# A change to a kernel

A Trainium2 kernel in raw Bass. Each change is traced through the code before it is run; then its result is given, and at the end why.

## The inputs

From the reference program:

~~~python
D_MODEL = 1024
BATCH = 1
SEQ = 512
DEPTH = 2
PLE_DIM = 256
D_FF = 2816
LN_EPS = 1e-5
RMS_EPS = 1e-6
DEEPNORM_ALPHA = (2 * DEPTH) ** 0.25
DEEPNORM_BETA = (8 * DEPTH) ** -0.25
GDN_HEADS = 8
GDN_DK = 64
GDN_DV = 64
GDN_CONV = 4
GDN_CHUNK = 64
SB_HEADS = 4
SB_DIM = 64
MLA_HEADS = 4
MLA_NOPE = 64
MLA_ROPE = 32
MLA_V = 64
MLA_Q_RANK = 256
MLA_KV_RANK = 128
ROPE_BASE = 10000.0
Q_BLOCK = 128
MIX_WIDTH = GDN_HEADS * GDN_DV + SB_HEADS * SB_DIM + MLA_HEADS * MLA_V
IN_WIDTHS = (
    GDN_HEADS * GDN_DK, GDN_HEADS * GDN_DK, GDN_HEADS * GDN_DV,
    GDN_HEADS * GDN_DV,
    GDN_HEADS, GDN_HEADS,
    SB_HEADS * SB_DIM, SB_HEADS * SB_DIM, SB_HEADS * SB_DIM,
    MLA_Q_RANK,
    MLA_KV_RANK + MLA_ROPE,
)
IN_TOTAL = int(sum(IN_WIDTHS))
IN_SPLITS = tuple(int(s) for s in np.cumsum(IN_WIDTHS)[:-1])
GDN_CONV_CH = 2 * GDN_HEADS * GDN_DK + GDN_HEADS * GDN_DV
DEPTH_2 = 1
CHUNK = 64
N_ATTN_HEADS = 8
HEAD_DIM = 64
D_ATTN = N_ATTN_HEADS * HEAD_DIM
def setup_inputs(seed=0):
    out = dict(first_inputs(seed))
    for name, value in second_inputs(seed + 1).items():
        if name != "x":
            out[name + "_2"] = value
    return out
def setup_inputs(seed=0):
    import zlib
    import numpy as np
    out = dict(_drawn_inputs(seed))
    spreads = {}
    factors = {'gdn_norm_w': 7.338,
     'mla_q_norm_w': 8.0,
     'mla_kv_norm_w': 8.0,
     'ffn1_post_g_2': 3.201,
     'lru_conv_b_2': 4.494,
     'lru_b_a_2': 64.0,
     'lru_b_i_2': 37.313,
     'attn_out_g_2': 8.425,
     'lru_out_g_2': 9.827,
     'ffn2_pre_g_2': 3.063,
     'ffn2_post_g_2': 4.179}
    for name, (base, spread) in spreads.items():
        noise = np.random.default_rng([zlib.crc32(name.encode()), seed]).standard_normal(out[name].shape)
        drawn = base * np.exp(spread * noise) if base else spread * noise
        out[name] = __import__('jax').numpy.asarray(drawn.astype(out[name].dtype))
    for name, factor in factors.items():
        out[name] = (out[name] * factor).astype(out[name].dtype)
    return out
~~~

## The kernel

This version passes the check below. Parts that the changes do not touch are left out, as marked.

~~~python
import itertools
import math
from contextlib import ExitStack, contextmanager
import concourse.bass as bass
import numpy as np
from concourse import mybir
F32 = mybir.dt.float32
F32R = mybir.dt.float32r
I32 = mybir.dt.int32
ALU = mybir.AluOpType
ACT = mybir.ActivationFunctionType
AX_X = mybir.AxisListType.X
P = 128
S = 512
NT = S // P
D = 1024
KD = D // P
DEPTH = 2
D_FF = 2816
KF = D_FF // P
KF_BLOCK = KF // 2
PLE = 256
KP = PLE // P
ALPHA = float((2 * DEPTH) ** 0.25)
LN_EPS = 1e-5
RMS_EPS = 1e-6
SLOTS = 4
HALVES = 2
GH, GD = 8, 64
GC = GH * GD // P
CHUNK = 64
CONV = 4
SBH, SBD = 4, 64
MH, NOPE, ROPE, MV = 4, 64, 32, 64
MQ = NOPE + ROPE
Q_RANK, KV_RANK = 256, 128
NOPE_ROWS = [slice(h % 2 * NOPE, (h % 2 + 1) * NOPE) for h in range(MH)]
ROPED_ROWS, FREE_ROWS = [64, 32, 96, 0], [96, 0, 64, 32]
AH, HD = 8, 64
D_ATTN = AH * HD
IH, ID = 8, 64
D_LRU = D - D_ATTN
LC = D_LRU // P
TOPK = min(256, S // 4)
BUCKETS = 32
LRU_C = 8.0
N_MOD = 9
BIG = 1.0e30
EXP_LN = "natural_log_exp_and_others"
CONSTS = ["ident", "ones", "minus_ones", "ones64", "half0", "half1", "incl64", "strict64", "before", "sum_after",
          "causal", "rotate"]
COMPACT = ["c_eye", "c_incl", "c_lv1", "c_lv2", "c_lv4", "c_lv8", "c_lv16", "c_lv32"]
def square_constants():
    a, b = np.arange(P)[:, None], np.arange(P)[None, :]
    same = a // CHUNK == b // CHUNK
    c = {
        "ident": a == b,
        "ones": np.ones((P, P)),
        "minus_ones": -np.ones((P, P)),
        "ones64": same,
        "half0": (a < CHUNK) & (b >= 0),
        "half1": (a >= CHUNK) & (b >= 0),
        "incl64": same & (a <= b),
        "strict64": same & (a > b),
        "before": a < b,
        "sum_after": -1.0 * (a >= b),
        "causal": np.where(b <= a, 0.0, -BIG),
    }
    j, i = np.arange(P)[:, None] % CHUNK, np.arange(CHUNK)[None, :]
    c["c_eye"], c["c_incl"] = j == i, j <= i
    for s in (1, 2, 4, 8, 16, 32):
        c[f"c_lv{s}"] = -1.0 * ((j // (2 * s) == i // (2 * s)) & (j % (2 * s) < s) & (i % (2 * s) >= s))
    rot = np.zeros((P, P))
    for at in range(0, P, ROPE):
        for m in range(ROPE // 2):
            rot[at + ROPE // 2 + m, at + m] = -1.0
            rot[at + m, at + ROPE // 2 + m] = 1.0
    c["rotate"] = rot
    return np.concatenate([np.asarray(c[n], np.float32) for n in CONSTS + COMPACT], axis=1)
def repeat(ap, axis, n):
    wide = ap.unsqueeze(axis)
    shape = list(wide.shape)
    shape[axis] = n
    return wide.broadcast_to(shape)
# ... lines 85 to 98 stand in the diff
        size = max(KD, KF_BLOCK) * P
        self.raw = sb("w_raw", [P, SLOTS, size], F32)
        self.high = sb("w_high", [P, HALVES, size], F32R)
        self.low = sb("w_low", [P, HALVES, size], F32R)
        sem = lambda n: ctx.enter_context(nc.semaphore(n))
        self.landed = [sem(f"w_landed{j}") for j in range(SLOTS)]
        self.rounded = sem("w_rounded")
        self.split = sem("w_split")
        self.used = sem("w_used")
        self.blocks, self.first = [], 0
        self.n_loaded = self.n_rounded = self.n_split = 0
    def begin(self, blocks):
        self.blocks = blocks
    def claim(self, count):
        self.first += count
        return self.first - count
    def load_upto(self, sp, g):
        while self.n_loaded <= min(g, len(self.blocks) - 1):
            n, (source, kt) = self.n_loaded, self.blocks[self.n_loaded]
            at_least(sp, self.split, n - SLOTS + 1)
            sp.dma_start(self.raw[:, n % SLOTS, :kt * P], source).then_inc(self.landed[n % SLOTS], 16)
            self.n_loaded += 1
    def round_upto(self, act, g):
        while self.n_rounded <= min(g, len(self.blocks) - 1):
            n, cols = self.n_rounded, self.blocks[self.n_rounded][1] * P
            act.wait_ge(self.landed[n % SLOTS], 16 * (n // SLOTS + 1))
            at_least(act, self.used, n - HALVES + 1)
            act.activation(self.high[:, n % HALVES, :cols], self.raw[:, n % SLOTS, :cols], ACT.Copy).then_inc(self.rounded, 1)
            self.n_rounded += 1
    def split_upto(self, dve, g):
        while self.n_split <= min(g, len(self.blocks) - 1):
            n, cols = self.n_split, self.blocks[self.n_split][1] * P
            dve.wait_ge(self.rounded, n + 1)
            dve.tensor_tensor(self.low[:, n % HALVES, :cols], self.raw[:, n % SLOTS, :cols],
                              self.high[:, n % HALVES, :cols].bitcast(F32), ALU.subtract).then_inc(self.split, 1)
            self.n_split += 1
    def multiply(self, pe, g, out, x_high, x_low, start, stop, k0=0, ready=None, part=None, order=None):
        kt = self.blocks[g][1]
        order = order or range(kt)
        places = range(kt) if part is None else part
        pe.wait_ge(self.split, g + 1)
        for place in places:
            k = order[place]
            if ready is not None:
                pe.wait_ge(ready, k0 + place + 1)
            w_high, w_low = (w[:, g % HALVES, k * P:(k + 1) * P] for w in (self.high, self.low))
            pe.matmul(out, w_high, x_high[:, k0 + k, :], start=start and place == 0, stop=False)
            pe.matmul(out, w_high, x_low[:, k0 + k, :], start=False, stop=False)
            mm = pe.matmul(out, w_low, x_high[:, k0 + k, :], start=False, stop=stop and place == kt - 1)
        if places[-1] == kt - 1:
            mm.then_inc(self.used, 1)
    def multiply_share(self, pe, g, at, out, x_high, x_low, k, chunks):
        pe.wait_ge(self.split, g + 1)
        w_high, w_low = (w[:, g % HALVES, at * P:(at + 1) * P] for w in (self.high, self.low))
        pe.matmul(out, w_high, x_high[:, k, :], start=k == 0, stop=False)
        pe.matmul(out, w_high, x_low[:, k, :], start=False, stop=False)
        mm = pe.matmul(out, w_low, x_high[:, k, :], start=False, stop=k == chunks - 1)
        if at == self.blocks[g][1] - 1:
            mm.then_inc(self.used, 1)
class Turner:
    names = ["turned", "turned_taken"]
    def __init__(self, nc, ctx, name):
        self.feat = ctx.enter_context(nc.sbuf_tensor(f"{name}_feat", [P, 2, S], F32))
        self.bank = ctx.enter_context(nc.psum_tensor(f"{name}_turned", [P, NT, P], F32))
    def signals(self, turned, turned_taken):
        self.turned, self.turned_taken = turned, turned_taken
    def tensor(self, pe, k, ident):
        at_least(pe, self.turned_taken, k)
        for t in range(NT):
            mm = pe.transpose(self.bank[:, t, :], self.feat[:, k % 2, t * P:(t + 1) * P], ident)
        mm.then_inc(self.turned, 1)
    def keep(self, act, k, bank):
        at_least(act, self.turned, k - 1)
        return act.activation(self.feat[:, k % 2, :], bank, ACT.Copy)
    def take(self, act, k, out, cols, scale=1.0):
        act.wait_ge(self.turned, k + 1)
        act.activation(out, self.bank[:, :, 0:cols], ACT.Copy, scale=scale).then_inc(self.turned_taken, 1)
def split_high(act, rounded, x_high, x, chunks):
    for k in range(chunks):
        act.activation(x_high[:, k, :], x[:, k, :], ACT.Copy).then_inc(rounded, 1)
# ... lines 179 to 182 left out
class Counted:
    def __init__(self, eng, sem):
        self.eng, self.sem, self.n = eng, sem, 0
# ... lines 186 to 189 left out
class SplitHalves:
    names = ["x_rounded", "x_ready"]
    def __init__(self, x):
        self.x = x
# ... lines 194 to 203 left out
class NormHalves:
# ... lines 205 to 207 left out
    def __init__(self, h, norm, gain, bias):
        self.h, self.rstd, self.mean, self.gain, self.bias = h, norm[:, 0, :], norm[:, 1, :], gain, bias
# ... lines 210 to 243 left out
class ModulatedHalves:
    names = ["x_scaled", "x_shifted", "x_rounded", "x_ready"]
    def __init__(self, x, r, weight, shift, buffers=None):
        self.x, self.r, self.weight, self.shift, self.buffers = x, r, weight, shift, buffers
# ... lines 248 to 273 left out
def feed_forward(nc, ws, name, halves, finish, norm, small=(), modulation=None, ahead=None):
    n_ps = 4
    first = ws.claim(IN_BLOCKS + OUT_BLOCKS)
    blocks = IN_BLOCKS + OUT_BLOCKS
    gate, prod = norm[:, 0, :], norm[:, 1, :]
    with ExitStack() as ctx:
        sb = lambda c, n, k: c.enter_context(nc.sbuf_tensor(f"{name}_{n}", [P, k, S], F32R))
        ps = ahead.product_banks if ahead else []
        ps = ps + [ctx.enter_context(nc.psum_tensor(f"{name}_ps{j}", [P, S], F32)) for j in range(len(ps), n_ps)]
# ... lines 283 to 289 left out
        with ExitStack() as inputs:
# ... lines 291 to 405 left out
class PleAhead:
    names = ["p_landed", "p_rounded", "p_ready"]
    CHUNKS = KD // 2
    def __init__(self, nc, ctx, layer, p):
        self.source = p
        self.banks = [ctx.enter_context(nc.psum_tensor(f"ple_proj{layer}_{j}", [P, S], F32)) for j in range(self.CHUNKS)]
        self.columns, self.origin, self.product_banks = self.banks[0], self.banks[1], self.banks[2:]
# ... lines 413 to 436 left out
class GatedHalves:
    names = ["x_rounded", "x_ready", "g_squared", "g_summed", "g_logged", "g_inverted", "g_gated", "g_normed"]
    ORDER = (*range(GC, KD), *range(GC))
    def __init__(self, m, const):
        self.m, self.const = m, const
# ... lines 442 to 494 left out
class MergeHalves:
    names = ["x_rounded", "x_ready", "m_squared_a", "m_squared_r", "m_summed", "m_logged", "m_inverted", "m_normed"]
    ORDER = tuple(range(KD))
    def __init__(self, m, const):
        self.m, self.const = m, const
# ... lines 500 to 542 left out
def out_proj(nc, ws, name, halves, finish):
    n_ps = 4
    first = ws.claim(KD)
    order = halves.ORDER
    with ExitStack() as ctx:
        x_high, x_low = (ctx.enter_context(nc.sbuf_tensor(f"{name}_x_{n}", [P, KD, S], F32R)) for n in ("high", "low"))
        ps = [ctx.enter_context(nc.psum_tensor(f"{name}_ps{j}", [P, S], F32)) for j in range(n_ps)]
# ... lines 550 to 598 left out
class LayerNorm:
# ... lines 600 to 602 left out
    def __init__(self, h, factor, norm, const, early, moved_first, last_added, origin_after, parts_after, squares_at, p_origin=None):
        self.p_origin = p_origin
        self.h, self.factor, self.rstd, self.mean = h, factor, norm[:, 0, :], norm[:, 1, :]
        self.ones, self.eps = const["ones"], const["ln_eps"]
        self.early, self.moved_first, self.last_added = early, moved_first, last_added
        self.origin_after, self.parts_after, self.squares_at = origin_after, parts_after, squares_at
# ... lines 609 to 613 left out
    def allocate(self, nc, ctx, name):
# ... lines 615 to 617 left out
        bank = lambda n: ctx.enter_context(nc.psum_tensor(f"{name}_{n}", [P, S], F32))
# ... lines 619 to 726 left out
def ple(nc, ws, name, halves, h, p_dram, early):
    first = ws.claim(KD + 1)
# ... lines 729 to 731 left out
    with ExitStack() as ctx:
        sb = lambda n, s, d=F32: ctx.enter_context(nc.sbuf_tensor(f"{name}_{n}", s, d))
        proj = early + [ctx.enter_context(nc.psum_tensor(f"{name}_proj", [P, S], F32))]
        ps = [ctx.enter_context(nc.psum_tensor(f"{name}_ps{j}", [P, S], F32)) for j in range(n_ps)]
# ... lines 736 to 796 left out
CONVS = 3 * GC
class StickBreaking:
# ... lines 799 to 802 left out
    def __init__(self, nc, ctx, name, m, const, scratch, w, bank):
        self.m, self.const, self.w, self.po = m, const, w, bank
        self.l1, self.z = scratch[:, 0:2, :], scratch[:, 2:4, :]
        self.soft = ctx.enter_context(nc.sbuf_tensor(f"{name}_soft", [P, 2, NT, S], F32R))
        self.sums_of = ctx.enter_context(nc.sbuf_tensor(f"{name}_sums_of", [P, 2, P], F32R))
        self.pz = [ctx.enter_context(nc.psum_tensor(f"{name}_z{j}", [P, S], F32)) for j in range(NT)]
# ... lines 809 to 885 left out
                pool.tensor_tensor(diagonal, diagonal.bitcast(F32), repeat(self.const["before"], 1, 2), ALU.mult)\
# ... lines 887 to 891 left out
                pool.tensor_tensor(self.w[:, s, d], self.w[:, s, d], self.const["before"], ALU.mult)\
                    .then_inc(self.w_masked, 1)
def mixer_proj(nc, ws, name, x_high, x_low, halves, m, const):
    n_ps = 3
    first = ws.claim(M1_BLOCKS)
    first_slot = M1_SQK + 2
    last = M1_GDN + CONVS
    lag = StickBreaking.LAG
    assert last - first_slot >= StickBreaking.STEPS + lag
    with ExitStack() as ctx:
        ps = [ctx.enter_context(nc.psum_tensor(f"{name}_ps{j}", [P, S], F32)) for j in range(n_ps)]
# ... lines 903 to 1015 left out
class Modulation:
    names = ["ada_landed", "ada_scaled", "ada_gathered", "ada_summed", "ada_taken"]
    def __init__(self, source, mod, c_silu, ones, layer, part, columns=None):
        self.columns = columns
        self.source, self.mod, self.c_silu, self.ones = source, mod, c_silu, ones
        self.at, self.first = ADA_SHARE * layer + ADA_PART * part, ADA_PART * part
    def allocate(self, nc, ctx, name):
        self.raw = ctx.enter_context(nc.sbuf_tensor(f"{name}_ada_raw", [P, KD * P], F32))
        self.gathered = ctx.enter_context(nc.sbuf_tensor(f"{name}_gathered", [P, 2, P], F32))
        self.columns = self.columns or ctx.enter_context(nc.psum_tensor(f"{name}_columns", [P, S], F32))
# ... lines 1026 to 1051 left out
class DeltaRule:
# ... lines 1053 to 1057 left out
    def __init__(self, nc, ctx, name, m, const):
        sb = lambda n, *s: ctx.enter_context(nc.sbuf_tensor(f"{name}_{n}", [P, *s], F32))
        unit = (NT, 2, CHUNK)
        self.m, self.const = m, const
        self.range, self.weight = (m.spare[:, j, :].rearrange("p (t a f) -> p t a f", t=NT, a=2) for j in range(2))
        self.wide = sb("wide", 2, NT, P)
        self.dec, self.nb, self.x, self.xt, self.y = (sb(n, 2, *unit) for n in ("dec", "nb", "x", "xt", "y"))
        self.lt, self.kv, self.kq = sb("lt", GC, *unit), sb("kv", GC, NT, 2, 2, CHUNK), sb("kq", GC, 2, *unit)
        self.wu = sb("wu", 2, NT, 2, 2, CHUNK)
        self.at, self.b = sb("at", 2, N_CHUNKS, CHUNK), sb("b", 2, N_CHUNKS, CHUNK)
        bank = lambda n: ctx.enter_context(nc.psum_tensor(f"{name}_{n}", [P, S], F32))
        self.py, self.px, self.pxt, self.free = ([bank(f"{n}{j}") for j in range(2)] for n in ("py", "px", "pxt", "free"))
# ... lines 1070 to 1076 left out
    def order(self):
        before = [(step, c) for step in ("exps", "gram", "keys", "values", "fade") for c in range(2)]
        for step, c in before:
            yield step, c, 0
        for group in range(GC // 2):
# ... lines 1082 to 1088 left out
            for c in pairs:
                yield "eye", c, 0
            for lv in range(1, ROUNDS + 1):
                for step in ("y", "z"):
                    for c in pairs:
                        yield step, c, lv
                        if group == 0:
                            yield from next(beside, ())
                    if group:
                        yield from next(beside, ())
            for rest in beside:
                yield from rest
            for step in ("wu", "aq", "b"):
                for c in pairs:
                    yield step, c, 0
            for c in pairs:
                yield "step", c, 1
            if group == GC // 2 - 1:
                for n in range(2, N_CHUNKS - 1):
                    for c in pairs:
                        yield "step", c, n
                for step in ("early", "late", "out"):
                    for c in pairs:
                        yield step, c, 0
# ... lines 1113 to 1442 left out
def gdn_chunks(nc, name, m, const):
    with ExitStack() as ctx:
# ... lines 1445 to 1461 left out
def two_pi_parts():
    parts, rest = [], TWO_PI
    for bits in (9, 11, 24):
        unit = 2.0 ** (math.floor(math.log2(abs(rest))) + 1 - bits)
        part = round(rest / unit) * unit
        parts.append(part)
        rest -= part
    return parts
def rope_tables(nc, name, pos_i, inv_freq, cos, sin, places, others):
    rows = slice(0, P)
    with ExitStack() as ctx:
# ... lines 1473 to 1507 left out
class PairAttention:
# ... lines 1509 to 1512 left out
    def __init__(self, nc, ctx, name, pairs, scale, const, outputs):
        sb = lambda n, *s: ctx.enter_context(nc.sbuf_tensor(f"{name}_{n}", [P, *s], F32))
        bank = lambda n, *s: ctx.enter_context(nc.psum_tensor(f"{name}_{n}", [P, *s], F32))
        self.units = [(g, t) for g in range(pairs) for t in range(NT)]
        self.count, self.pairs, self.scale, self.ident = len(self.units), pairs, scale, const["ident"]
        self.steps = self.count + self.RING
        self.p, self.pt, self.diag = sb("p", self.RING, 2, S), sb("pt", 2, 2, S), sb("diag", self.RING, 2, P)
        self.top, self.shift, self.total, self.inverse = (sb(n, self.RING, 2) for n in ("top", "shift", "total", "inverse"))
        self.ps = [bank(f"s{j}", 2, S) for j in range(2)]
        self.pr, self.po = [bank(f"t{j}", S) for j in range(2)], [bank(f"o{j}", S) for j in range(outputs)]
# ... lines 1523 to 1597 left out
class LatentAttention(PairAttention):
    def __init__(self, nc, ctx, name, m, const):
        PairAttention.__init__(self, nc, ctx, name, MH // 2, float(MQ) ** -0.5, const, 1)
        self.m, self.causal = m, const["causal"]
# ... lines 1602 to 1604 left out
    def masked(self, dve, own, n):
        w, ps = self.width(n), self.ps[n % 2]
        last = ps[:, :, w - P:w]
        own(dve.tensor_tensor(last, last, repeat(self.causal, 1, 2), ALU.add))
# ... lines 1609 to 1615 left out
class LatentPreparation:
    names = ["squared", "summed", "inverted", "normed", "projected", "copied", "rotated", "roped", "shared", "zeroed", "k_done",
             "k_taken", "v_done", "v_taken", "w_landed"]
    def __init__(self, m, const, spare, norms, products, rotations):
        self.m, self.const = m, const
        self.sq, self.rq, self.rkv, self.turned, self.qr = spare[:, 0:3, :], *(spare[:, j, :] for j in range(3, 7))
        self.pn, self.pp, self.pr = norms, products, rotations
# ... lines 1623 to 1729 left out
class DeltaGates:
    names = ["biased", "soft", "g_ready", "plus_one", "sums_done", "exps_ready", "sq_ready", "norm_done", "norm_ready", "normed_qk",
             "copied_gates"]
    def __init__(self, nc, ctx, name, m, const, bank):
        sb = lambda n, *s: ctx.enter_context(nc.sbuf_tensor(f"{name}_{n}", [P, *s], F32))
        self.m, self.const, self.bank = m, const, bank
        self.x, self.na, self.sp, self.ea, self.eb = (sb(n, NT, GH) for n in ("x", "na", "sp", "ea", "eb"))
        self.width = NT * GH
        self.ex, self.sq, self.r = sb("ex", 2 * self.width + N_CHUNKS * GH), m.spare, m.sq
# ... lines 1739 to 1800 left out
def latent_attention(nc, name, m, const, dram):
    with ExitStack() as ctx:
        att = LatentAttention(nc, ctx, name, m, const)
        spare = ctx.enter_context(nc.psum_tensor(f"{name}_norms", [P, S], F32))
# ... lines 1805 to 1861 left out
def first_mixer(nc, ws, name, halves, m, const, dram):
    sb = lambda ctx, n, s, d=F32: ctx.enter_context(nc.sbuf_tensor(f"{name}_{n}", s, d))
    with ExitStack() as small:
        m.sv, m.mq, m.ckv = sb(small, "sv", [P, NT, SBH * SBD]), sb(small, "mq", [P, 2, S]), sb(small, "ckv", [P, S])
        m.kr, m.sq, m.sk = sb(small, "kr", [P, S]), sb(small, "sq", [P, 2, S]), sb(small, "sk", [P, 2, S])
        with ExitStack() as inputs:
            x_high, x_low = sb(inputs, "x_high", [P, KD, S], F32R), sb(inputs, "x_low", [P, KD, S], F32R)
            mixer_proj(nc, ws, name + "_proj", x_high, x_low, halves, m, const)
        with ExitStack() as latent:
# ... lines 1871 to 1890 left out
class SquareSum:
    names = ["final", "next_squared", "next_summed", "next_logged", "next_ready"]
    RING = 3
    def __init__(self, x, r, const):
        self.x, self.r, self.ones, self.eps = x, r, const["ones"], const["rms_eps"]
# ... lines 1896 to 1912 left out
def first_factor(nc, name, following, table_dram, hot_dram, rows_dram):
    with ExitStack() as ctx:
# ... lines 1915 to 1943 left out
class RmsResidual:
    PARTS = ((0, 2), (2, 4), (4, 6), (6, 8))
    def __init__(self, x, weight, const, following, squares_at, out=None):
        self.x, self.weight, self.following, self.squares_at, self.out = x, weight, following, squares_at, out
        self.ones, self.eps = const["ones"], const["rms_eps"]
        self.names = ["squared", "summed", "total_done", "logged", "inverted", "scaled", "added", "out_stored"]
        if following:
            self.names += following.names
# ... lines 1952 to 2013 left out
    def sync(self, sp):
        if self.out is not None:
# ... lines 2016 to 2019 left out
class KeySelection:
# ... lines 2021 to 2023 left out
    def __init__(self, nc, ctx, name, m):
        sb = lambda n, s: ctx.enter_context(nc.sbuf_tensor(f"{name}_{n}", s, F32))
        self.m = m
        self.relu, self.score, self.best = sb("relu", [P, self.RING, S]), sb("score", [P, S]), sb("best", [P, 8])
        self.ps = [ctx.enter_context(nc.psum_tensor(f"{name}_ps{j}", [P, S], F32)) for j in range(self.RING)]
        self.steps = []
        for t in range(1, NT):
            self.steps += [("score", t, i) for i in range(IH)] + [("strike", t, r) for r in range(TOPK // 8)]
            self.steps.append(("mark", t, 0))
    def signals(self, *sems):
        self.scored, self.rectified, self.added, self.limited, self.struck, self.marked, self.cleared = sems
# ... lines 2035 to 2085 left out
class Recurrence:
    names = ["lam_negated", "lam_softened", "slopes", "gates_done", "sigmoids", "i_x", "decays", "variance", "rooted", "driven",
             "scanned", "rec_step", "lam_step"]
    def __init__(self, nc, ctx, name, m, banks):
        sb = lambda n: ctx.enter_context(nc.sbuf_tensor(f"{name}_{n}", [P, LC], F32))
        self.m, self.banks = m, banks
        self.lam, self.slope, self.minus, self.twice = (sb(n) for n in ("soft", "slope", "minus", "twice"))
        self.r, self.i, self.th = m.v, m.k, m.gate
        self.a, self.a2 = m.o[:, 0:LC, :], m.o[:, AC:AC + LC, :]
# ... lines 2095 to 2148 left out
def second_proj(nc, ws, name, x_high, x_low, halves, m, const, small):
    n_ps = 3
    first = ws.claim(M2_BLOCKS)
    with ExitStack() as ctx:
        ps = [ctx.enter_context(nc.psum_tensor(f"{name}_ps{j}", [P, S], F32)) for j in range(n_ps)]
# ... lines 2154 to 2267 left out
                    if n == M2_QI:
                        pe.wait_ge(small_landed, 16 * len(small))
                    for c in gates_at.get(n, ()):
                        pe.wait_ge(convolved, c + 1)
                        rec.tensor(pe, c)
                    if n == M2_Q:
                        pe.wait_ge(taken, M2_WI + 1)
                        pe.wait_ge(rec.sigmoids, 2 * LC)
                    for step in steps(n):
                        chosen.tensor(pe, step)
class SparseAttention(PairAttention):
    def __init__(self, nc, ctx, name, m, const):
        PairAttention.__init__(self, nc, ctx, name, AH // 2, 1.0, const, 2)
        self.m = m
        self.added = ctx.enter_context(nc.sbuf_tensor(f"{name}_added", [P, 2, 2, S], F32))
    def scores(self, pe, g, t, a, ps):
        w, rows = (t + 1) * P, slice(a * HD, (a + 1) * HD)
        return pe.matmul(ps[:, a, 0:w], self.m.q[rows, g, t * P:w], self.m.k[rows, g, 0:w], start=True, stop=True)
    def gpsimd(self, pool):
        for n, (g, t) in enumerate(self.units):
            w = self.width(n)
            at_least(pool, self.max_ready, n - 1)
            if t == 0 and g:
                pool.wait_ge(self.bias_landed[g - 1], 16)
            bias = self.m.bias[:, 2 * (g - 1):2 * g, :] if g else self.m.bias_first[:, :, :]
            pool.tensor_tensor(self.added[:, n % 2, :, 0:w], bias[:, :, S - w:S],
                               repeat(self.m.drop[:, t, 0:w], 1, 2), ALU.add).then_inc(self.added_ready, 1)
    def masked(self, dve, own, n):
        w, p = self.width(n), self.p[:, n % self.RING, :, :]
        dve.wait_ge(self.added_ready, n + 1)
        own(dve.tensor_tensor(p[:, :, 0:w], self.ps[n % 2][:, :, 0:w], self.added[:, n % 2, :, 0:w], ALU.add))
        return p[:, :, 0:w]
    def exponents(self, n, a):
        return self.p[:, n % self.RING, a, 0:self.width(n)]
    def values(self, h, s):
        return self.m.v[:, s, h * HD:(h + 1) * HD]
    def out(self, g):
        return self.m.o[:, g, :]
def bias_stretches(copies, g):
    return bass.AP(copies.tensor, copies.offset + 2 * g * P * REL_ROW + P - 1, [[REL_ROW - 1, P], [P * REL_ROW, 2], [1, S]])
def sparse_attention(nc, name, m, const, copies):
    with ExitStack() as ctx:
        att = SparseAttention(nc, ctx, name, m, const)
        landed = [f"landed{g}" for g in range(1, AH // 2)]
        with stage(nc, name, ["gated", *landed, *att.names]) as (block, gated, *sems):
            att.bias_landed = sems[:len(landed)]
            att.signals(*sems[len(landed):])
            @block.sync
            def _(sp):
                for g, sem in enumerate(att.bias_landed, 1):
                    sp.dma_start(m.bias[:, 2 * (g - 1):2 * g, :], bias_stretches(copies, g)).then_inc(sem, 16)
            @block.tensor
            def _(pe):
                for n in range(att.steps):
                    att.tensor(pe, n)
            @block.vector
            def _(dve):
                own = Counted(dve, att.dve_step)
                for n in range(att.steps):
                    att.vector(dve, n, own)
            @block.scalar
            def _(act):
                act.preload_act_table_set(EXP_LN)
                for n in range(att.steps):
                    att.scalar(act, n)
            @block.gpsimd
            def _(pool):
                att.gpsimd(pool)
                pool.wait_ge(att.added_ready, att.count)
                for c in range(LC):
                    pool.tensor_tensor(m.o[:, AC + c, :], m.o[:, AC + c, :], m.gate[:, c, :], ALU.mult).then_inc(gated, 1)
def second_weights(nc, name, mod, gains, weights):
    with stage(nc, name, ["made"]) as (block, made):
        @block.vector
        def _(dve):
            for part in range(3):
                scale, gate = (mod[:, (3 * part + j) * KD:(3 * part + j + 1) * KD] for j in (1, 2))
                dve.scalar_tensor_tensor(weights[:, 2 * part, :], scale, 1.0, gains[:, 2 * part, :], ALU.add, ALU.mult)\
                    .then_inc(made, 1)
                dve.scalar_tensor_tensor(weights[:, 2 * part + 1, :], gate, 1.0 if part == 1 else 0.5,
# ... lines 2348 to 2353 stand in the diff
        squares = sb(top, "squares", [P, len(CONSTS) * P + len(COMPACT) * CHUNK])
        const = {n: squares[:, k * P:(k + 1) * P] for k, n in enumerate(CONSTS)}
        for k, n in enumerate(COMPACT):
            at = len(CONSTS) * P + k * CHUNK
            const[n] = squares[:, at:at + CHUNK]
        eps = sb(top, "eps", [P, 2])
        const["rms_eps"], const["ln_eps"] = eps[:, 0:1], eps[:, 1:2]
        mod, c_silu = sb(top, "mod", [P, N_MOD * KD]), sb(top, "c_silu", [P, KD])
        ws = WeightStream(nc, top)
        norm = sb(top, "norm", [P, 2, S])
        gains = sb(top, "gains", [P, 6, KD])
        with stage(nc, "constants", ["eps_set"]) as (block, eps_set):
            @block.vector
            def _(dve):
                dve.memset(const["rms_eps"], RMS_EPS).then_inc(eps_set, 1)
                dve.memset(const["ln_eps"], LN_EPS / ALPHA ** 2).then_inc(eps_set, 1)
        with ExitStack() as first:
            m = Buffers()
            m.cos, m.sin = sb(first, "cos", [P, S]), sb(first, "sin", [P, S])
            with ExitStack() as ctx:
                pos, freq = sb(ctx, "pos", [P, S], I32), sb(ctx, "freq", [P, 1])
                rope_tables(nc, "rope", pos, freq, m.cos, m.sin,
                            [(pos[:, :], t["positions"].broadcast_to([P, S])), (freq[:, :], t["freq"])],
                            [(c_silu[:, :], t["c"]), (mod[:, :], t["b_ada"]), (gains[:, :, :], t["gains"]),
                             (h[:, :, :], t["x"]), (squares[:, :], t["squares"])])
                with stage(nc, "silu", ["silu_done"]) as (block, silu_done):
                    @block.scalar
                    def _(act):
                        act.activation(c_silu[:, :], c_silu[:, :], ACT.Silu).then_inc(silu_done, 1)
            layers = [{k: v[layer] for k, v in t.items() if k in LAYERED} for layer in range(DEPTH)]
            ws.begin([block for w in layers for block in first_blocks(w)] + second_blocks(t))
            for layer in range(DEPTH):
                with ExitStack() as own:
                    first_layer(nc, ws, h, m, const, layers[layer], own, mod, c_silu, layer, norm)
        second_block(nc, ws, h, mod, gains, const, t, norm, out)
class Buffers:
    pass
LAYERED = ["ffa_in", "ffa_out", "mix_in", "mix_out", "ffb_in", "ffb_out", "ple_gate", "ple_proj", "p", "conv_w",
           "dt_bias", "a_log", "gdn_norm", "q_norm", "kv_norm", "w_uq", "w_ukv", "ln", "w_ada"]
def first_blocks(w):
    at = lambda name, count, kt: [(w[name][n], kt) for n in range(count)]
    feed_forward_of = lambda name: at(name + "_in", IN_BLOCKS, KD) + at(name + "_out", OUT_BLOCKS, KF_BLOCK)
    return (feed_forward_of("ffa") + at("mix_in", M1_BLOCKS, KD) + at("mix_out", KD, KD) + feed_forward_of("ffb")
            + at("ple_proj", 1, KD) + at("ple_gate", PLE_LATE, KD) + [(w["ple_proj"][1], KD)]
            + [(w["ple_gate"][m], KD) for m in range(PLE_LATE, KD)])
def second_blocks(w):
    at = lambda name, count, kt: [(w[name][n], kt) for n in range(count)]
    feed_forward_of = lambda name: at(name + "_in", IN_BLOCKS, KD) + at(name + "_out", OUT_BLOCKS, KF_BLOCK)
    return feed_forward_of("ffn1") + at("mix2_in", M2_BLOCKS, KD) + at("mix2_out", KD, KD) + feed_forward_of("ffn2")
def first_layer(nc, ws, h, m, const, t, ctx, mod, c_silu, layer, norm):
    sb = lambda c, n, s: c.enter_context(nc.sbuf_tensor(f"{n}{layer}", s, F32))
    m.conv_w, m.dt_bias, m.a_log = sb(ctx, "conv_w", [P, CONVS, CONV]), sb(ctx, "dt_bias", [P, GH]), sb(ctx, "a_log", [P, GH])
    m.norm_w, m.q_norm, m.kv_norm = sb(ctx, "gdn_norm", [P, 1]), sb(ctx, "q_norm", [P, 2]), sb(ctx, "kv_norm", [P, 1])
    ln = sb(ctx, "ln", [P, 6, KD])
    m.gates = sb(ctx, "gates", [P, NT, 2 * GH])
    m.g, m.beta, m.decay, m.after = (sb(ctx, n, [P, NT, GH]) for n in ("g", "beta", "decay", "after"))
    m.total = sb(ctx, "total", [P, S // CHUNK, GC])
    params = [
        (m.conv_w[:, :, :], t["conv_w"]), (m.dt_bias[:, :], t["dt_bias"].broadcast_to([P, GH])),
        (m.a_log[:, :], t["a_log"].broadcast_to([P, GH])), (m.norm_w[:, :], t["gdn_norm"]),
        (m.q_norm[:, :], t["q_norm"]), (m.kv_norm[:, :], t["kv_norm"]), (ln[:, :, :], t["ln"])]
    m.spare = norm
    modulation = [Modulation(t["w_ada"], mod, c_silu, const["ones"], layer, part) for part in range(2)]
    normed = lambda k: NormHalves(h, norm, ln[:, 2 * k, :], ln[:, 2 * k + 1, :])
    feed_forward(nc, ws, f"ffa{layer}", SplitHalves(h), feed_forward_norm(h, norm, const), norm, params, modulation[0])
    with ExitStack() as mixer:
        m.o, m.gdn = sb(mixer, "heads_out", [P, KD, S]), sb(mixer, "gdn", [P, 4 * GC, S])
        first_mixer(nc, ws, f"mix{layer}", normed(0), m, const, t)
        out_proj(nc, ws, f"mix_out{layer}", GatedHalves(m, const), mixer_norm(h, norm, const))
    with ExitStack() as late:
        ahead = PleAhead(nc, late, layer, t["p"])
        modulation[1].columns = ahead.columns
        feed_forward(nc, ws, f"ffb{layer}", normed(1), feed_forward_norm(h, norm, const, ahead.origin), norm, (), modulation[1], ahead)
        ple(nc, ws, f"ple{layer}", normed(2), h, t["p"], ahead.banks)
def second_block(nc, ws, x, mod, gains, const, t, norm, out):
    with ExitStack() as ctx:
        sb = lambda c, n, s, d=F32: c.enter_context(nc.sbuf_tensor(f"b2_{n}", s, d))
        weights = sb(ctx, "weights", [P, 6, KD])
        second_weights(nc, "b2_weights", mod, gains, weights)
        r = sb(ctx, "r", [P, S])
# ... lines 2434 to 2445 left out
        with ExitStack() as mixer:
# ... lines 2447 to 2451 left out
            with ExitStack() as parts:
# ... lines 2453 to 2457 left out
                with ExitStack() as index:
# ... lines 2459 to 2488 left out
def _columns(w, starts):
    parts = []
    for start, width in starts:
# ... lines 2492 to 2494 left out
        parts.append(part)
# ... lines 2496 to 2509 left out
def _lay_out(i):
# ... lines 2511 to 2526 left out
    roped = sorted(range(MH), key=lambda h: ROPED_ROWS[h])
# ... lines 2528 to 2570 left out
~~~

## The check

Each version is built for the chip and then run in the instruction-level simulator with its race detector on. The run must end, and the outputs must be finite and agree with the reference within bounds. A version can fail by a data race, a semaphore race, a deadlock, NaN or inf, wrong values, a read of memory that it has not written, or a refusal by the build. The simulator fills memory that was never written with NaN and refuses most reads of bytes that still belong to an earlier tile.

## Change 1, to the kernel above

~~~diff
--- before.py
+++ after.py
@@ -85,14 +85,23 @@
 def at_least(eng, sem, value):
     if not isinstance(value, int) or value > 0:
         eng.wait_ge(sem, value)
+class Retired:
+    def __init__(self):
+        self.held = None
+    def exchange(self, ctx):
+        if self.held is not None:
+            self.held.close()
+        self.held = ctx
 @contextmanager
 def stage(nc, name, names):
-    with ExitStack() as ctx:
-        sems = [ctx.enter_context(nc.semaphore(f"{name}_{n}")) for n in names]
-        with nc.Block() as block:
-            yield (block, *sems)
-        nums = [s.num for s in sems]
-        nc.all_engine_barrier(sems_to_clear=range(min(nums), max(nums) + 1))
+    ctx = ExitStack()
+    sems = [ctx.enter_context(nc.semaphore(f"{name}_{n}")) for n in names]
+    with nc.Block() as block:
+        yield (block, *sems)
+    nums = [s.num for s in sems]
+    nc.gpsimd.sem_clear(range(min(nums), max(nums) + 1))
+    RETIRED.exchange(ctx)
+RETIRED = Retired()
 class WeightStream:
     def __init__(self, nc, ctx):
         sb = lambda n, s, d: ctx.enter_context(nc.sbuf_tensor(n, s, d))
@@ -2348,6 +2357,7 @@
                                          gains[:, 2 * part + 1, :], ALU.mult, ALU.mult).then_inc(made, 1)
 def build(nc, t, out):
     with ExitStack() as top:
+        RETIRED.held = None
         def sb(ctx, n, s, d=F32):
             return ctx.enter_context(nc.sbuf_tensor(n, s, d))
         h = sb(top, "state", [P, KD, S])
~~~

### Trace

1. The hunks in order.
- Hunk 1a adds `class Retired`, which holds one `ExitStack` and closes the earlier one when a new one is handed in.
- Hunk 1b alters `stage`. The semaphores are no longer released when the stage ends. The line `nc.all_engine_barrier(sems_to_clear=range(min(nums), max(nums) + 1))` goes, and `nc.gpsimd.sem_clear(range(min(nums), max(nums) + 1))` followed by `RETIRED.exchange(ctx)` replaces it.
- Hunk 1c adds the module-level `RETIRED = Retired()`.
- Hunk 2 sets `RETIRED.held = None` at the start of `build`.
- No SBUF or PSUM buffer, shape or tile index is altered. The release of every stage's semaphore numbers is touched, and so is the order between consecutive stages.

2. Hunk 1a, bookkeeping. At the first stage `held` is None, so nothing closes and `held` becomes stage 1's stack. At the end of stage 2, stage 1's stack closes and its numbers return to the free pool. At the end of stage n, stage n-1's numbers are freed. The final stack is never closed, which only leaves numbers allocated. Stage n+1 therefore allocates while stage n is still held, and can take stage n-1's numbers. At most two stages hold numbers at once. The printed name lists are below the 256 semaphores on the core, of which some are reserved, though the longest lists are left out, so the sum cannot be formed.

3. Hunk 1b, what now orders the stages. Before, all engines met at a barrier that also cleared, so no engine entered the next stage before the clear. Now one engine, gpsimd, performs the clear. The Trainium skill's architecture overview states that each engine has its own instruction stream and that engines synchronise only through semaphores. So the clear orders only gpsimd's own later instructions.

4. Is the clear ordered after the stage's own waits? `with nc.Block() as block:` ends just before it. If the end of a block joins all engines, every wait of that stage lies before the clear. If it does not, gpsimd could clear a semaphore that `dve` or `pe` still waits on. Whether the block joins is not printed. The one-stage delay in `Retired` makes sense only if it does, so the next steps grant that join.

5. Under that join, is the clear of stage n ordered before the reuse of exactly its own numbers? Stage n's numbers stay allocated during stage n+1 and are reissued in n+2 at the earliest. Gpsimd clears, then passes through block n+1 and its closing join, then stage n+2 starts. That closes the case for the stage's own numbers.

6. The argument covers only the numbers in `nums`, but the clear covers `range(min(nums), max(nums) + 1)`. Is every number in that range one of the stage's own? In the old code each stage released all its numbers before the next allocated. Now releases are one stage late and the stages differ in size, and the run may be broken. The sizes must be traced.

7. First trips. `WeightStream` takes 4 `landed` semaphores plus `rounded`, `split`, `used`, before any stage. Call them 0 to 6, counted relative to the allocator's first number. A free number is taken here as the lowest, or as the last returned; both give the same here.
- "constants" has one name, `eps_set`: number 7. It becomes held.
- The rope stage inside `rope_tables` has k names (lines left out): 8 to 7+k. At its end 7 is freed and rope is held.
- "silu" has one name, `silu_done`: number 7. At its end 8 to 7+k are freed and 7 is held.
- The feed-forward stage, with N names: 8 to 7+N. At its end 7 is freed, and the feed-forward numbers are held.

8. The following stage (the mixer projection, many names) takes 7 first, then has to skip the held 8 to 7+N and goes on from 8+N. Its `nums` are {7, 8+N, ...}, with min 7 and max at least 8+N if it has two or more names. At its end gpsimd clears 7 through that max, so the clear includes 8 to 7+N, which belong to the feed-forward stage. Those are retired and idle at that moment, so the value is not yet harmed. But `RETIRED.exchange(ctx)` then frees 8 to 7+N at once.

9. The next stage allocates its names from 8 upwards, the very numbers inside the range just given to `sem_clear`. Its other engines leave the previous block and begin incrementing and waiting on them, while gpsimd may still be executing the clear. Nothing printed lies between: no wait on the clear, no barrier. An early `.then_inc(..., 1)` or a DMA's `16` can land before the clear and be wiped, or after it. The one-stage delay of step 5 does not protect these numbers, because they were cleared by a neighbour one stage later.

10. A middle instance with a printed size: `second_weights` uses `stage(nc, name, ["made"])`, one name, after the many-named `ple` stage and before the next feed-forward. Under step 7's assumption about the allocator, one-name stages beside many-name stages can again split runs. An allocator that hands numbers out in a ring would break runs at the wrap, and the same spanning range would follow there. The allocator is not printed, so this is a strong inference, not a certainty.

11. Do memory accesses across stages lose their order? SBUF and PSUM buffers are freed and reused between stages, for instance the banks of `feed_forward`. With the block's join granted they remain ordered; the clear touches no memory. Without the join they would also race, and the semaphore clear would race too. DMAs have completion waits inside the stages that are left out.

12. Hunk 2. `RETIRED.held = None` stops a second build from closing a stack of an earlier `nc`. It runs before the first stage, so nothing live is dropped. The global `RETIRED` is defined after `stage` but before any call, so the name resolves.

13. Weighing. Own-number reuse is sound if the block joins. The spanning range is not: where a stage's numbers do not form one run, a clear can cover numbers that the very next stage increments, with no order between. If the block does not join, the clear races with the stage's own waits. Both roads give a clear unordered with waits or increments, ahead of any wrong value or hang. The remaining chance of passing rests on an unseen barrier at block entry or an allocator that keeps runs whole. The forecast is a semaphore race.

Verdict before the run: it fails with a semaphore race (chance of passing: 27 in 100).

### Result

The version failed with a semaphore race.

~~~text
SemaphoreRace: DVE (I-8377) increments semaphore 128:ffb0_n_scaled from 0 to 1 but is not ordered after Pool (I-7808), which cleared it: on hardware the increment may land before that and be discarded.
~~~

## Trying a fix

Steps 6 to 9 found this fault, through the spanning range. Semaphore 128 is now `ffb0_n_scaled`; Pool's I-7808 is likely the clear of the stage just before, and DVE's I-8377 the unordered increment. The repair must confine each clear to the stage's own numbers.

~~~diff
--- before.py
+++ after.py
@@ -100,5 +100,6 @@
         yield (block, *sems)
     nums = [s.num for s in sems]
-    nc.gpsimd.sem_clear(range(min(nums), max(nums) + 1))
+    for num in nums:
+        nc.gpsimd.sem_clear(range(num, num + 1))
     RETIRED.exchange(ctx)
 RETIRED = Retired()
~~~

Every cleared number now stays allocated through the following stage, so Pool passes that stage's closing join before anyone can reuse it. The barrier stays removed. One-name stages already issued a clear of a single number, so the form is known to build. The remaining risk is that the join does not order Pool's clears, or that I-7808 was the clear of the stage that formerly owned 128; the run's having come as far as `ffb0` speaks for the join. Chance of passing: 82 in 100.

The patched version passed the check.

The run confirms that clearing each number in `nums` separately removes the race, and bears out the forecast's trust in the block's join; it does not show which stage issued I-7808, and the patched version was not run on a chip. The patch cures the fault and adds no barrier. It gives up the single range clear for one clear per semaphore. No other printed place makes such a clear.

## Why change 1 failed

The message gives the deciding rule: an increment not ordered after a clear may be discarded. Here the range from `min(nums)` to `max(nums)` also covered number 128, which the clearing stage did not own: the patch leaves the allocation as it was and takes only such numbers out of each clear, and the race is gone. The architecture page of the Trainium skill adds that engines synchronise only through semaphores. Before the change, `nc.all_engine_barrier(sems_to_clear=...)` made the clear part of a barrier of all engines. A chip could lose the increment and then hang at a wait (not run).

The trace in hindsight. The verdict was right. Steps 6, 8 and 9 decided it. Step 7's numbers agree with the printed names under its assumption about the allocator, and step 8's range follows. Steps 4, 7 and 10 rested on the unprinted block join, name lists and allocator. The patched version passes with no barrier or join beyond what the block itself gives, which settles step 4's doubt for the checker; the memory races that step 11 feared without a join do not appear there either. The pass also supports step 5. The run reported `ffb0`, a later stage than the one after the mixer projection to which steps 8 and 9 point, so it supports their mechanism but not their concrete numbers and stages.

To carry over. When a barrier with a clear becomes a one-engine clear with delayed release, check that no number in the cleared range is used again before something orders that use after the clear; a min-to-max range can include numbers that are freed at once.
